# A change to a kernel

A Trainium2 kernel in raw Bass. Each change is traced through the code before it is run; then its result is given, and at the end why.

## The inputs

From the reference program:

~~~python
D_MODEL = 2048
BATCH = 1
SEQ = 512
DEPTH = 1
HG_WIDTH = 1024
HG_HEADS = 8
HG_HEAD_DIM = HG_WIDTH // HG_HEADS
HG_CHUNK = 32
RW_WIDTH = 1024
RW_HEAD_DIM = 64
RW_HEADS = RW_WIDTH // RW_HEAD_DIM
RW_DECAY_LORA = 64
RW_AAA_LORA = 64
RW_MV_LORA = 32
RW_GATE_LORA = 160
RW_SHIFT_WIDTH = 3 * RW_WIDTH + RW_DECAY_LORA + RW_AAA_LORA + RW_GATE_LORA
IN_WIDTH = 4 * HG_WIDTH + RW_SHIFT_WIDTH + 2 * D_MODEL
IN_SPLITS = (HG_WIDTH, 2 * HG_WIDTH, 3 * HG_WIDTH, 4 * HG_WIDTH,
             4 * HG_WIDTH + RW_SHIFT_WIDTH, 4 * HG_WIDTH + RW_SHIFT_WIDTH + D_MODEL)
RW_SPLITS = (RW_WIDTH, 2 * RW_WIDTH, 3 * RW_WIDTH, 3 * RW_WIDTH + RW_DECAY_LORA,
             3 * RW_WIDTH + RW_DECAY_LORA + RW_AAA_LORA)
N_GROUPS = 4
EXPERTS_PER_GROUP = 8
N_EXPERTS = N_GROUPS * EXPERTS_PER_GROUP
TOP_K_IN_GROUP = 2
D_EXPERT = 512
DISPATCH_BLOCK = 128
NORM_EPS = 1e-6
RW_GN_EPS = 64e-5
kernel_name = 'hybrid_hgrn2_rwkv7_hier_moe'
~~~

The reference program's inputs, by name, type and shape:

~~~text
x: float32 [1, 512, 2048]
norm_mix_w: float32 [1, 2048]
w_in: float32 [1, 2048, 11552]
hgrn_lb_raw: float32 [1, 1024]
hgrn_onorm_w: float32 [1, 128]
rw_mu: float32 [1, 3360]
rw_w0: float32 [1, 1024]
rw_w_up: float32 [1, 64, 1024]
rw_a0: float32 [1, 1024]
rw_a_up: float32 [1, 64, 1024]
rw_g_up: float32 [1, 160, 1024]
rw_k_k: float32 [1, 1024]
rw_k_a: float32 [1, 1024]
rw_r_k: float32 [1, 16, 64]
rw_ln_w: float32 [1, 1024]
rw_ln_b: float32 [1, 1024]
rw_v0: float32 [0, 1024]
rw_v_down: float32 [0, 1024, 32]
rw_v_up: float32 [0, 32, 1024]
w_branch_hg: float32 [1, 1024, 2048]
w_branch_rw: float32 [1, 1024, 2048]
w_out: float32 [1, 2048, 2048]
norm_ffn_w: float32 [1, 2048]
router_group_w: float32 [1, 2048, 4]
router_group_b: float32 [1, 4]
router_expert_w: float32 [1, 2048, 32]
router_expert_b: float32 [1, 32]
expert_w_gate: float32 [1, 32, 2048, 512]
expert_w_up: float32 [1, 32, 2048, 512]
expert_w_down: float32 [1, 32, 512, 2048]
final_norm_w: float32 [2048]
~~~

## The kernel

This version passes the check below. Parts that the changes do not touch are left out, as marked.

~~~python
from contextlib import ExitStack
import numpy as np
import concourse.bass as bass
from concourse import mybir
ALU = mybir.AluOpType
ACT = mybir.ActivationFunctionType
F32 = mybir.dt.float32
F32R = mybir.dt.float32r
BF16 = mybir.dt.bfloat16
I32 = mybir.dt.int32
U32 = mybir.dt.uint32
AX_X = mybir.AxisListType.X
P = 128
D = 2048
T = 512
KT = D // P
TT = T // P
WIDTH = 1024
HEADS = WIDTH // P
HG_CHUNK = 32
RW_CHUNK = 64
RW_COL = 4 * WIDTH
LORA_COL = RW_COL + 3 * WIDTH
GATE_COL = LORA_COL + 288
N_GROUPS, PER_GROUP = 4, 8
N_EXPERTS = N_GROUPS * PER_GROUP
D_EXPERT = 512
SLOTS = 64
MAX_BLOCKS = 2 * T // SLOTS + N_EXPERTS
HG_GATES = 2
MIN_BLOCKS = 2 * T // SLOTS
TABLE_BLOCKS = MAX_BLOCKS + 4
NOWHERE = 1 << 20
N_COLUMNS = MAX_BLOCKS + 4
NORM_EPS = 1e-6
GN_EPS = 64e-5
PASSES = 3
CONST = {n: i for i, n in enumerate(
    ["ident", "ones", "block64", "causal", "prefix", "ramp", "mask64", "lower_step1", "step2_step4", "step8_step16",
     "step32_ident"])}
ROWS = {}
for _n, _k in (("mu_r", 8), ("mu_k", 8), ("mu_v", 8), ("mu_wa", 1), ("mu_g1", 1), ("mu_g2", 1), ("w0", 8), ("a0", 8),
               ("k_k", 8), ("k_a", 8), ("r_k", 8), ("ln_w", 8), ("ln_b", 8), ("lb", 8), ("onorm", 1),
               ("norm_mix", 16), ("norm_ffn", 16)):
# ... lines 45 to 55 stand in the diff
    step = {m: (x >= m) & (x < 2 * m) & (s < t) for m in (1, 2, 4, 8, 16, 32)}
    c["mask64"] = np.concatenate([s < t, s <= t], 1)
    c["lower_step1"] = np.concatenate([s > t, step[1]], 1)
# ... lines 59 to 65 stand in the diff
        ctx.callback(self.clear)
    def clear(self):
        if self.sems:
            self.nc.clear_and_free_semaphores(self.sems)
            self.nc.all_engine_barrier()
    def sb(self, name, shape, dt=F32):
        return self.ctx.enter_context(self.nc.sbuf_tensor(name, shape, dt))
    def shared(self, *tiles):
        views = []
        for tile in tiles[:-1]:
            with ExitStack() as short:
                views.append(short.enter_context(self.nc.sbuf_tensor(*tile)))
        return views + [self.ctx.enter_context(self.nc.sbuf_tensor(*tiles[-1]))]
    def psum(self, name, shape, dt=F32):
        return self.ctx.enter_context(self.nc.psum_tensor(name, shape, dt))
    def sem(self, *names):
        s = [self.nc.alloc_semaphore(n) for n in names]
        self.sems += s
        return s[0] if len(s) == 1 else s
class Order:
    def __init__(self, eng, sem, base=0):
        self.eng, self.sem, self.base, self.n = eng, sem, base, 0
    def done(self, ins):
        self.n += 1
        ins.then_inc(self.sem, 1)
    def wait(self):
        self.eng.wait_ge(self.sem, self.base + self.n)
def wait_apart(eng, passed, sem, value):
    eng.wait_ge(sem, value)
    eng.sem_inc(passed, 1)
def product(pe, out, w_hi, w_lo, x_hi, x_lo, first, last):
    pe.matmul(out, w_hi, x_hi, start=first, stop=False, skip_group_check=True)
    pe.matmul(out, w_hi, x_lo, start=False, stop=False, skip_group_check=True)
    return pe.matmul(out, w_lo, x_hi, start=False, stop=last, skip_group_check=True)
def dense_pass(pe, out, ring, slot, x_hi, x_lo, n):
    k, which = n // PASSES, n % PASSES
    w = ring["lo"][slot] if which == 2 else ring["hi"][slot]
    x = x_lo if which == 1 else x_hi
    return pe.matmul(out, w[:, k, :], x[:, k, :], start=(n == 0), stop=(n == PASSES * KT - 1), skip_group_check=True)
def make_ring(mem, tag, sems, inner=(KT, P), depth=2):
    return {
        "raw": [mem.sb(f"{tag}_raw{s}", [P, *inner]) for s in range(depth)],
        "hi": [mem.sb(f"{tag}_hi{s}", [P, *inner], F32R) for s in range(depth)],
        "lo": [mem.sb(f"{tag}_lo{s}", [P, *inner], F32R) for s in range(depth)],
        "raw_in": [sems.sem(f"{tag}_raw_in{s}") for s in range(depth)],
        "hi_done": sems.sem(f"{tag}_hi_done"), "lo_done": sems.sem(f"{tag}_lo_done"),
        "unit_done": sems.sem(f"{tag}_unit_done"), "passed": sems.sem(f"{tag}_loads_passed"),
        "depth": depth,
    }
def ring_load(sp, ring, slot, m, src):
    wait_apart(sp, ring["passed"], ring["lo_done"], m + 1)
    sp.dma_start(ring["raw"][slot][:], src).then_inc(ring["raw_in"][slot], 16)
def ring_hi(act, ring, slot, m, turn):
    act.wait_ge(ring["raw_in"][slot], 16 * turn + 16)
    act.wait_ge(ring["unit_done"], m + 1)
    act.activation(ring["hi"][slot][:], ring["raw"][slot][:], ACT.Copy).then_inc(ring["hi_done"], 1)
def ring_lo(dve, ring, slot, m):
    dve.wait_ge(ring["hi_done"], m + 1)
    dve.tensor_tensor(ring["lo"][slot][:], ring["raw"][slot][:], ring["hi"][slot][:].bitcast(F32),
                      ALU.subtract).then_inc(ring["lo_done"], 1)
def ring_ready(pe, ring, m):
    pe.wait_ge(ring["lo_done"], m + 1 + ring["depth"])
def ring_used(eng, ring, m):
    eng.wait_ge(ring["unit_done"], m + 1 + ring["depth"])
def k_tiles(matrix):
    return matrix.rearrange("(k p) n -> p k n", p=P)
def phase_norm(nc, io, keep):
    with ExitStack() as ctx:
        mem = Memory(nc, ctx)
        x_sb = mem.sb("x_sb", [P, TT, D])
        sq = mem.sb("x_square", [P, D])
        rows = mem.sb("param_rows", [P, P])
        var, rstd, tmp = mem.sb("x_var", [P, TT]), mem.sb("x_rstd", [P, TT]), mem.sb("x_rstd_tmp", [P, TT])
        BANKS = 7
        tr = [mem.psum(f"x_tr{b}", [P, T]) for b in range(BANKS)]
        par_ps = mem.psum("param_ps", [P, P])
        x_in = [mem.sem(f"x_in{t}") for t in range(TT)]
        ring, w_first = keep["ring"], k_tiles(io["w_in"][0])
        rows_in, const_in, zeroed = mem.sem("rows_in", "const_in", "rows_zeroed")
        sq_done, ms_ready, act_o, dve_o = mem.sem("sq_done", "ms_ready", "norm_act_o", "norm_dve_o")
        scaled, turned, hi_done, lo_done = mem.sem("x_scaled", "x_turned", "xn_hi_done", "xn_lo_done")
        par_done, par_turned = mem.sem("par_done", "par_turned")
        block = ctx.enter_context(nc.Block(no_gpsimd_drain=True))
        @block.sync
        def _(sp):
            def load_x(t):
# ... lines 152 to 158 stand in the diff
                     (ROWS["mu_wa"][0], mu[24 * P:26 * P].rearrange("(a b) -> a b", b=P), 2),
                     (ROWS["mu_g2"][0], mu[26 * P - 96:26 * P + 32].rearrange("(a b) -> a b", b=P), 1)]
            for name, key in (("w0", "rw_w0"), ("a0", "rw_a0"), ("k_k", "rw_k_k"), ("k_a", "rw_k_a"),
                              ("ln_w", "rw_ln_w"), ("ln_b", "rw_ln_b"), ("lb", "hgrn_lb_raw"),
                              ("onorm", "hgrn_onorm_w"), ("norm_mix", "norm_mix_w"), ("norm_ffn", "norm_ffn_w")):
                lists.append((ROWS[name][0], io[key][0].rearrange("(a b) -> a b", b=P), ROWS[name][1]))
            lists.append((ROWS["r_k"][0], io["rw_r_k"][0].rearrange("(a c) d -> a (c d)", c=2), 8))
            for first, src, n in lists:
                sp.dma_start(rows[first:first + n, :], src).then_inc(rows_in, 16)
            load_x(2)
            load_x(3)
            for u, first in enumerate((WIDTH, 0)):
                sp.dma_start(ring["raw"][u][:], w_first[:, :, first:first + P]).then_inc(ring["raw_in"][u], 16)
        @block.scalar
        def _(act):
            order = Order(act, act_o)
            for t in range(TT):
                act.wait_ge(x_in[t], 16)
                if t:
                    order.wait()
                order.done(act.activation(sq[:], x_sb[:, t, :], ACT.Square, accum_out=var[:, t:t + 1]))
                act.wait_ge(ms_ready, t + 1)
                act.activation(tmp[:, t:t + 1], rstd[:, t:t + 1], ACT.Sqrt).then_inc(sq_done, 1)
            act.wait_ge(ring["raw_in"][0], 16)
            act.activation(ring["hi"][0][:], ring["raw"][0][:], ACT.Copy).then_inc(ring["hi_done"], 1)
            act.wait_ge(par_done, 1)
            for k in range(KT):
                act.wait_ge(turned, (TT - 1) * min(BANKS, KT) + k + 1 if k < BANKS else TT * k + TT)
                w = keep["par"][:, ROWS["norm_mix"][0] + k:ROWS["norm_mix"][0] + k + 1]
                act.activation(keep["xn_hi"][:, k, :], tr[k % BANKS][:], ACT.Copy, scale=w).then_inc(hi_done, 1)
        @block.vector
        def _(dve):
            order = Order(dve, dve_o)
            dve.memset(rows[:], 0.0).then_inc(zeroed, 1)
            def tile(t):
                c = slice(t, t + 1)
                dve.wait_ge(act_o, t + 1)
                dve.tensor_scalar(rstd[:, c], var[:, c], 1.0 / D, NORM_EPS, ALU.mult, ALU.add).then_inc(ms_ready, 1)
                dve.wait_ge(sq_done, t + 1)
                order.done(dve.reciprocal(var[:, c], tmp[:, c]))
                order.wait()
                order.done(dve.tensor_tensor(tmp[:, c], var[:, c], var[:, c], ALU.mult))
                order.wait()
                order.done(dve.tensor_tensor(tmp[:, c], tmp[:, c], rstd[:, c], ALU.mult))
                order.wait()
                order.done(dve.tensor_scalar(tmp[:, c], tmp[:, c], -0.5, 1.5, ALU.mult, ALU.add))
# ... lines 205 to 225 left out
        def _(pe):
            ident = keep["const"][:, CONST["ident"], :]
            pe.wait_ge(const_in, 16)
# ... lines 229 to 249 left out
def branch_params(dve, keep):
    made = Order(dve, keep["const_made"])
    made.done(dve.tensor_scalar(keep["one_ka"][:], keep["par"][:, ROWS["k_a"][0]:ROWS["k_a"][0] + 8], -1.0, 1.0,
# ... lines 253 to 255 left out
    made.done(dve.tensor_tensor(e, raw, raw, ALU.subtract))
    made.wait()
    made.done(dve.tensor_scalar(e, e, 1.0, None, ALU.add))
    made.wait()
    made.done(dve.reciprocal(one, e))
    made.wait()
    made.done(dve.tensor_tensor(one, one, e, ALU.mult))
    made.wait()
    made.done(dve.tensor_tensor(lb, one, one, ALU.subtract))
    made.wait()
    made.done(dve.tensor_scalar(rest, lb, -1.0, 1.0, ALU.mult, ALU.add))
    made.wait()
    keep["params_made"] = made.n
def phase_hgrn(nc, io, keep, block, sems):
# ... lines 270 to 274 left out
    with ExitStack() as ctx:
        mem = Memory(nc, ctx)
# ... lines 277 to 403 left out
        def _(dve):
# ... lines 405 to 408 left out
            mask = keep["const"][:, CONST["causal"], :].rearrange("p (a t) -> p a t", a=1).to_broadcast([P, TT, P])
# ... lines 410 to 468 left out
        def _(pe):
            pe.sem_inc(ring["unit_done"], 2)
            ident = keep["const"][:, CONST["ident"], :]
            def head(i, last):
# ... lines 473 to 528 left out
                pe.matmul(mn_ps[:], keep["const"][:, CONST["ones"], :], o_sq[:], start=True, stop=True).then_inc(mean_done, 1)
# ... lines 530 to 543 left out
def phase_rwkv(nc, io, keep, block, sems, early):
# ... lines 545 to 554 left out
    DECAY = float(np.exp(-0.5))
# ... lines 556 to 558 left out
    with ExitStack() as ctx:
        mem = Memory(nc, ctx)
# ... lines 561 to 605 left out
        keep.update(ring_before=BEFORE, rw_gate_stored=gate_stored, rw_gates=16 * (HG_GATES * (PAIRS - 1) + LAST_UNITS),
                    rw_last_y=last_y, rw_y_stored=y_stored)
# ... lines 608 to 776 left out
        def _(dve):
            const = lambda n, half: keep["const"][:, CONST[n], RW_CHUNK * half:RW_CHUNK * half + RW_CHUNK]
            eight = lambda a, n: a.rearrange("p (a t) -> p a t", a=1).to_broadcast([P, 8, n])
            mask = eight(keep["const"][:, CONST["mask64"], :], P)
            lower, step1, ident64 = (const(*c) for c in (("lower_step1", 0), ("lower_step1", 1), ("step32_ident", 1)))
            steps = [const(*c) for c in (("step2_step4", 0), ("step2_step4", 1), ("step8_step16", 0), ("step8_step16", 1),
# ... lines 783 to 935 left out
        def _(pe):
            ident = keep["const"][:, CONST["ident"], :]
            block64 = keep["const"][:, CONST["block64"], :]
# ... lines 939 to 1123 left out
        mem = Memory(nc, ctx)
# ... lines 1125 to 1137 left out
        keep.update(branch_parts=parts, h_squares_done=squares, h_ready=h_ready)
# ... lines 1139 to 1251 left out
            for f in range(2):
                branch(f, f, merge_slot(f), half)
            with pe.Fori(1, half) as j:
                for q in range(2):
                    f = 2 * j + q
                    ring_ready(pe, ring, BEFORE + f)
                    pe.wait_ge(parts, f - 1)
                    branch(f, q, merge_slot(q), 0)
            for j in range(N_OUT):
                out = banks[j % 2]
                for kq in range(4):
                    f = KT + 4 * j + kq
                    if j == 0:
                        pe.wait_ge(sum_lo, 4 * kq + 4)
                    ring_ready(pe, ring, BEFORE + f)
                    w_h, w_l = tile4(ring["hi"][merge_slot(f)]), tile4(ring["lo"][merge_slot(f)])
                    for t in range(TT):
                        if kq == 0 and j >= 2:
                            pe.wait_ge(h_ready, 4 * (j - 2) + t + 1)
                        s = slice(t * P, (t + 1) * P)
                        for k in range(4):
                            a, last = 4 * kq + k, kq == 3 and k == 3
                            pe.matmul(out[t], m_hi[:, a, s], w_h[:, k, :], start=(a == 0), stop=False, skip_group_check=True)
                            pe.matmul(out[t], m_hi[:, a, s], w_l[:, k, :], start=False, stop=False, skip_group_check=True)
                            mm = pe.matmul(out[t], m_lo[:, a, s], w_h[:, k, :], start=False, stop=last,
                                           skip_group_check=True)
                        if kq == 3:
                            mm.then_inc(group_done, 1)
                    if kq < 3:
                        mm.then_inc(ring["unit_done"], 1)
                    else:
                        pe.wait_ge(group_done, 4 * j + 4)
                        pe.sem_inc(ring["unit_done"], 1)
def expert_rows(io, key, e, n):
    w = io[key][0][e]
    return w[:, 4 * P * n:4 * P * (n + 1), :].rearrange("a (p j) c -> p (a j) c", j=4)
def load_pair(sp, io, keep, e, n):
    sp.dma_start(keep["w_gate"][n][:], expert_rows(io, "expert_w_gate", e, n)).then_inc(keep["pair_in"][n], 16)
    sp.dma_start(keep["w_up"][n][:], expert_rows(io, "expert_w_up", e, n)).then_inc(keep["pair_in"][n], 16)
def load_down(sp, io, keep, e, n):
    src = io["expert_w_down"][0][e, P * n:P * (n + 1), :].rearrange("a p c -> (a p) c")
    sp.dma_start(keep["w_down"][n][:], src).then_inc(keep["down_in"][n], 16)
def route_loads(sp, io, keep):
    pre, router_in = keep["pre"], keep["router_in"]
    sp.wait_ge(keep["branch_parts"], KT)
    for part, key in ((slice(0, N_GROUPS), "router_group"), (slice(N_GROUPS, N_GROUPS + N_EXPERTS), "router_expert")):
# ... lines 1298 to 1321 stand in the diff
    for n in range(2 * TT):
        made.done(ts(pre["value"][:, n:n + 1], place, float(T * (n // TT) + P * (n % TT) + 1), None, ALU.add))
# ... lines 1324 to 1334 stand in the diff
def moe_words():
    class Count:
        def __init__(self):
            self.words = 0
        def sb(self, name, shape, dt=F32):
            self.words += -(-int(np.prod(shape[1:])) // 32) * 32
            return np.empty(shape, np.uint8)
    count = Count()
    moe_tiles(count, {})
    return count.words
def moe_tiles(mem, keep):
    n_logits = N_GROUPS + N_EXPERTS
    keep["w_final"] = mem.sb("final_norm_rows", [P, D])
    pre = {"w_router": mem.sb("w_router", [P, KT, n_logits]), "bias": mem.sb("router_bias", [P, n_logits]),
           "w_perm": mem.sb("w_ffn_norm", [P, KT]), "fold": mem.sb("rt_fold", [P, n_logits]),
           "lg_t": mem.sb("logits_t", [P, T]), "ones_e": mem.sb("rt_ones_e", [P, N_EXPERTS]),
           "limits": mem.sb("rt_limits", [P, PER_GROUP]), "ramp_late": mem.sb("rt_ramp_late", [P, PER_GROUP]),
# ... lines 1352 to 1358 stand in the diff
    keep["tok_table"], keep["row_table"] = (mem.sb(n, [SLOTS, N_COLUMNS], U32) for n in ("tok_table", "row_table"))
    for k in ("gate", "up"):
        keep["w_" + k] = [mem.sb(f"ex_w_{k}{n}", [P, 4, D_EXPERT]) for n in range(4)]
    keep["w_down"] = [mem.sb(f"ex_w_down{n}", [P, D]) for n in range(D_EXPERT // P)]
    both = mem.sb("y_rows", [P, D])
    keep["y_rows"] = [both[SLOTS * s:SLOTS * s + SLOTS, :] for s in range(2)]
def phase_route(nc, io, keep, block, mem, sems):
    NL = N_GROUPS + N_EXPERTS
    PG, E = PER_GROUP, N_EXPERTS
    TC = 2 * TT
    h, xg = keep["h"], keep["xg"]
    bank = keep["banks"]
    pre = keep["pre"]
    w_r, bias, fold, lg_t, ones_e, limits, ramp_late, from_middle, evens, value, empty, ceiling, slots, expert_slot = (pre[n] for n in (
        "w_router", "bias", "fold", "lg_t", "ones_e", "limits", "ramp_late", "from_middle", "evens", "value", "empty", "ceiling",
        "slots", "expert_slot"))
    no_token = pre["no_token"]
    of_first, in_first = mem.sb("rt_of_first", [P, TT, P]), mem.sb("rt_in_first", [P, TT, 2])
    first_f, first_tok = mem.sb("rt_first_f", [SLOTS, 1]), mem.sb("rt_first_tok", [SLOTS, 1], U32)
    rs_slot = [mem.sb(f"rs_slot{s}", [P, 1]) for s in range(2)]
    rs_table = mem.sb("rs_table", [P, N_COLUMNS])
    rs_choice = mem.sb("rt_rs_choice", [P, 2, TT])
    keep["first_tok"] = first_tok
    keep.update(rs_slot=rs_slot, rs_table=rs_table)
    h_t = [mem.sb(f"h_t{s}", [P, T]) for s in range(4)]
    var, rstd, tmp = (mem.sb("h_" + n, [P, TT]) for n in ("var", "rstd", "rstd_tmp"))
    lg = mem.sb("logits", [P, TT, NL])
    one = lambda n: mem.sb("rt_" + n, [P, TT, 1])
    eight = lambda n: mem.sb("rt_" + n, [P, TT, PG])
    gmax, gsum, p_group, best, second, ratio, first_at, denom = (one(n) for n in (
        "gmax", "gsum", "p_group", "best", "second", "ratio", "first_at", "denom"))
    eq, sel_g, cand, el, sel1, sel2 = (eight(n) for n in ("eq", "sel_g", "cand", "el", "sel1", "sel2"))
    part = mem.sb("rt_part", [P, TT, N_GROUPS, PG])
    m = [mem.sb(f"rt_m{c}", [P, TT, N_GROUPS, PG]) for c in range(2)]
    m12, slot_e, late_e = (mem.sb("rt_" + n, [P, TT, E]) for n in ("m12", "slot_e", "late_e"))
    from_first = pre["from_first"]
    prod = mem.sb("rt_prod", [P, 2, TT, E])
    blocks, ends, start = (mem.sb("rt_" + n, [P, E]) for n in ("blocks", "ends", "start"))
    slot_f, in_block, at_block = (mem.sb("rt_" + n, [P, TC]) for n in ("slot_f", "in_block", "at_block"))
    over = mem.sb("rt_over", [P, E, PG])
    of_slot, of_block = mem.sb("rt_of_slot", [P, TC, P]), mem.sb("rt_of_block", [P, TC, 2, N_COLUMNS])
    row_f, none_f, wrap_f = (mem.sb("rt_" + n, [SLOTS, N_COLUMNS]) for n in ("row_f", "none_f", "wrap_f"))
    is_past, of_expert = mem.sb("rt_is_past", [P, E]), mem.sb("rt_of_expert", [P, 1])
    pairs, total = mem.sb("rt_pairs", [P, MAX_BLOCKS // 2]), mem.sb("rt_total", [P, 1])
    turn_ps = [bank[n][:] for n in (2, 3, 4, 5)]
    lgt_ps, lg_ps = bank[0], bank[1][:, 0:TT * NL].rearrange("p (t n) -> p t n", n=NL)
    rank_ps = bank[6][:, 0:(TT + 1) * E].rearrange("p (t e) -> p t e", e=E)
    tables_ps, expert_ps = bank[7][:, 0:2 * N_COLUMNS], bank[1][0:1, 256:256 + P]
    table_ps, rs_ps, first_ps = tables_ps[0:SLOTS, 0:N_COLUMNS], tables_ps[:, N_COLUMNS:2 * N_COLUMNS], bank[0][:, 0:2]
# ... lines 1408 to 1413 left out
    after = lambda eng, name: eng.wait_ge(dve_o, at[name])
# ... lines 1415 to 1419 left out
    ramp = keep["const"][:, CONST["ramp"], :]
    place = ramp[:, P - 1:P]
    @block.sync
    def _(sp):
# ... lines 1424 to 1428 left out
        sp.dma_start(keep["w_final"][:], io["final_norm_w"].rearrange("(a d) -> a d", a=1).to_broadcast([P, D])
                     ).then_inc(keep["router_in"], 16)
    @block.vector
    def _(dve):
        order = Order(dve, dve_o)
        tt, ts, stt = dve.tensor_tensor, dve.tensor_scalar, dve.scalar_tensor_tensor
        def step(ins):
            order.done(ins)
            order.wait()
# ... lines 1438 to 1448 left out
        mark("var", ts(rstd[:], var[:], 1.0 / D, NORM_EPS, ALU.mult, ALU.add))
# ... lines 1450 to 1454 left out
        step(ts(tmp[:], tmp[:], -0.5, 1.5, ALU.mult, ALU.add))
# ... lines 1456 to 1463 left out
        for t in range(TT):
            last = stt(lg[:, t, :], lg_ps[:, t, :], rstd[:, t:t + 1], bias[:], ALU.mult, ALU.add)
# ... lines 1466 to 1469 left out
        ramp4 = lambda n: ramp[:, 0:n].rearrange("p (a g) -> p a g", a=1).to_broadcast([P, TT, n])
        late4 = lambda n: ramp_late[:, 0:n].rearrange("p (a g) -> p a g", a=1).to_broadcast([P, TT, n])
        def choose(sel, values, top, n):
            step(dve.tensor_reduce(top[:], values, AX_X, ALU.max))
            step(tt(eq[:, :, 0:n], values, bc(top[:], n), ALU.is_equal))
            step(stt(eq[:, :, 0:n], eq[:, :, 0:n], -float(P), late4(n), ALU.mult, ALU.add))
            step(dve.tensor_reduce(first_at[:], eq[:, :, 0:n], AX_X, ALU.min))
            step(tt(sel[:, :, 0:n], ramp4(n), bc(first_at[:], n), ALU.is_equal))
        groups = lg[:, :, 0:N_GROUPS]
        by_group = lambda a: a.rearrange("p t (a e) -> p t a e", a=1).to_broadcast([P, TT, N_GROUPS, PG])
        group_mask = sel_g[:, :, 0:N_GROUPS].rearrange("p t (g a) -> p t g a", a=1).to_broadcast([P, TT, N_GROUPS, PG])
        choose(sel_g, groups, gmax, N_GROUPS)
        step(tt(part[:], lg[:, :, N_GROUPS:NL].rearrange("p t (g e) -> p t g e", e=PG), group_mask, ALU.mult))
        step(dve.tensor_reduce(el[:], part[:].rearrange("p t g e -> p t e g"), AX_X, ALU.add))
        choose(sel1, el[:], best, PG)
        order.done(tt(m[0][:], by_group(sel1[:]), group_mask, ALU.mult))
        step(stt(cand[:], sel1[:], -3.0e38, el[:], ALU.mult, ALU.add))
        choose(sel2, cand[:], second, PG)
        step(tt(m[1][:], by_group(sel2[:]), group_mask, ALU.mult))
        flat = lambda a: a[:].rearrange("p t g e -> p t (g e)")
        mark("mask", tt(m12[:], flat(m[0]), flat(m[1]), ALU.add))
        order.wait()
        for c in range(2):
            order.done(dve.tensor_copy(rs_choice[:, c, :], rstd[:]))
        order.done(tt(in_first[:, :, 0], m12[:, :, 0], value[:, 0:TT], ALU.mult))
        order.done(tt(in_first[:, :, 1], m12[:, :, 0], rstd[:], ALU.mult))
        dve.wait_ge(pe_done, RANK_DONE)
        mark("first", tt(of_first[:], rank_ps[:, 0:TT, 0:1].to_broadcast([P, TT, P]),
                         slots[:].rearrange("p (a s) -> p a s", a=1).to_broadcast([P, TT, P]), ALU.is_equal))
        step(tt(over[:], rank_ps[:, TT, :].rearrange("p (e a) -> p e a", a=1).to_broadcast([P, E, PG]),
                limits[:].rearrange("p (a g) -> p a g", a=1).to_broadcast([P, E, PG]), ALU.is_gt))
        step(dve.tensor_reduce(blocks[:], over[:], AX_X, ALU.add))
        dve.wait_ge(pe_done, FIRST_DONE)
        order.done(dve.tensor_copy(rs_slot[0][:], first_ps[:, 1:2]))
        step(ts(first_f[:], first_ps[0:SLOTS, 0:1], 0.0, no_token[:], ALU.is_equal, ALU.mult))
        mark("first_tokens", stt(first_tok[:], first_ps[0:SLOTS, 0:1], -1.0, first_f[:], ALU.add, ALU.add))
        step(dve.tensor_tensor_scan(ends[:], ones_e[:], blocks[:], 0.0, ALU.mult, ALU.add))
        order.done(tt(pairs[:], ends[:, E - 1:E].to_broadcast([P, MAX_BLOCKS // 2]), evens[:], ALU.is_gt))
        step(stt(start[:], ends[:], float(E - 1), blocks[:], ALU.add, ALU.subtract))
        step(dve.tensor_reduce(total[:], pairs[:], AX_X, ALU.add))
        mark("n_blocks", ts(keep["n_blocks"][:], total[0:1, :], 2.0, float(E), ALU.mult, ALU.add))
        step(stt(start[:], start[:], float(SLOTS), expert_slot[:], ALU.mult, ALU.subtract))
        all_t = lambda a: a[:].rearrange("p (a e) -> p a e", a=1).to_broadcast([P, TT, E])
        step(stt(late_e[:], rank_ps[:, 0:TT, :], float(SLOTS), all_t(start), ALU.is_ge, ALU.mult))
        step(tt(late_e[:], late_e[:], all_t(from_first), ALU.add))
        step(tt(slot_e[:], late_e[:], rank_ps[:, 0:TT, :], ALU.add))
        for c in range(2):
            order.done(tt(prod[:, c], flat(m[c]), slot_e[:], ALU.mult))
        order.wait()
        step(dve.tensor_reduce(slot_f[:], prod[:].rearrange("p c t e -> p (c t) e"), AX_X, ALU.add))
# ... lines 1520 to 1525 stand in the diff
        step(tt(of_block[:, :, 1, :], wide(at_block, N_COLUMNS), along(ramp[:, 0:N_COLUMNS], N_COLUMNS), ALU.is_equal))
        order.done(tt(of_block[:, :, 0, :], of_block[:, :, 1, :], wide(value, N_COLUMNS), ALU.mult))
        order.wait()
        mark("hot", tt(of_block[:, :, 1, :], of_block[:, :, 1, :], rs_choice[:].rearrange("p c (t a) -> p (c t) a", a=1).to_broadcast(
            [P, TC, N_COLUMNS]), ALU.mult))
        step(ts(is_past[:], ends[:], place, None, ALU.is_le))
        step(dve.tensor_reduce(of_expert[:], is_past[:], AX_X, ALU.add))
        mark("past", ts(of_expert[:], of_expert[:], float(E - 1), None, ALU.min))
        keep["route_order"] = order
    def rest(dve):
        order = keep["route_order"]
        tt, ts, stt = dve.tensor_tensor, dve.tensor_scalar, dve.scalar_tensor_tensor
        def step(ins):
            order.done(ins)
            order.wait()
        def mark(name, ins):
            order.done(ins)
            at[name] = order.n
# ... lines 1544 to 1552 stand in the diff
        mark("rows", dve.tensor_copy(keep["row_table"][:], row_f[:]))
        order.done(dve.tensor_copy(keep["blk_expert"][:, 0:1], ramp[0:1, E - 1:E]))
        dve.wait_ge(pe_done, EXPERT_DONE)
        mark("blocks", dve.tensor_copy(keep["blk_expert"][:, 1:MAX_BLOCKS - E + 2], expert_ps[:, 0:MAX_BLOCKS - E + 1]))
        mark("ratio", tt(ratio[:], second[:], best[:], ALU.subtract))
        mark("groups", tt(cand[:, :, 0:N_GROUPS], groups, bc(gmax[:], N_GROUPS), ALU.subtract))
        dve.wait_ge(act_done, EXP_RATIO_DONE)
        step(ts(denom[:], gsum[:], 1.0, None, ALU.add))
        step(dve.reciprocal(denom[:], denom[:]))
        dve.wait_ge(act_done, EXP_GROUPS_DONE)
        step(dve.tensor_reduce(best[:], cand[:, :, 0:N_GROUPS], AX_X, ALU.add))
        step(dve.reciprocal(p_group[:], best[:]))
        wts = keep["weights"]
        step(tt(wts[:, 0, :], p_group[:, :, 0], denom[:, :, 0], ALU.mult))
        step(tt(wts[:, 1, :], wts[:, 0, :], gsum[:, :, 0], ALU.mult))
    @block.gpsimd
    def _(pool):
        pool.wait_ge(keep["branch_parts"], KT)
        pool.memset(lg_t[:], 0.0).then_inc(zero_ready, 1)
        pool.wait_ge(zero_ready, 1)
        pool.memset(keep["xg_both"][:], 0.0).then_inc(zero_ready, 1)
        pool.wait_ge(keep["hn_stored"], 16 * TT)
    @block.scalar
    def _(act):
        def copy(k):
            act.wait_ge(turned, k + 1)
            if k >= 4:
                act.wait_ge(lgt_done, k // 2 - 1)
            act.activation(h_t[k % 4][:], turn_ps[k % 4], ACT.Copy).then_inc(h_t_ready, 1)
        copy(0)
        after(act, "var")
        act.activation(tmp[:], rstd[:], ACT.Sqrt).then_inc(act_done, 1)
        for k in range(2, KT, 2):
            copy(k)
        act.wait_ge(zero_ready, 2)
        act.wait_ge(lgt_done, KT // 2)
        act.activation(lg_t[low, :], lgt_ps[low, :], ACT.Copy).then_inc(lgt_read, 1)
    def exps(act):
        after(act, "ratio")
        act.activation(gsum[:], ratio[:], ACT.Exp).then_inc(act_done, 1)
        after(act, "groups")
        act.activation(cand[:, :, 0:N_GROUPS], cand[:, :, 0:N_GROUPS], ACT.Exp).then_inc(act_done, 1)
    @block.tensor
    def _(pe):
        ident, ones = keep["const"][:, CONST["ident"], :], keep["const"][:, CONST["ones"], :]
        h_ready = keep["h_ready"]
# ... lines 1599 to 1630 left out
        pe.matmul(rank_ps[:, 0:TT, :], keep["const"][:, CONST["prefix"], :], m12[:], start=True, stop=False,
# ... lines 1632 to 1640 left out
    def tables(pe):
        ident = keep["const"][:, CONST["ident"], :]
# ... lines 1643 to 1648 left out
def phase_experts(nc, io, keep, block, mem, sems):
# ... lines 1650 to 1653 left out
    idx, y_idx = ([mem.sb(f"ex_{n}{s}", [SLOTS, 1], U32) for s in range(2)] for n in ("idx", "y_idx"))
    xg, y_sb, w_perm, bank = keep["xg"], keep["y_rows"], keep["pre"]["w_perm"], keep["banks"]
    x_t = [mem.sb(f"ex_xt_sb{s}", [P, KT, SLOTS]) for s in range(2)]
    sig, h_sb = (mem.sb("ex_" + n, [P, D_EXPERT]) for n in ("sig_gate", "h"))
    act_g = sig
    h_t = mem.sb("ex_ht_sb", [P, DC, SLOTS])
    by_slot = lambda b: b[:].rearrange("p (k s) -> p k s", s=SLOTS)
    gate_up, down_ps, x_ps, h_ps = bank[4], [bank[0], bank[1]], [by_slot(bank[2]), by_slot(bank[3])], by_slot(bank[5])[:, 0:DC, :]
    low, high = slice(0, SLOTS), slice(SLOTS, P)
    rs = keep["rs_slot"]
    unit_used = sems.sem("ex_unit_used")
    idx_ready, y_idx_ready, y_stored, y_free, loads_passed = sems.sem("ex_idx_ready", "ex_y_idx_ready", "ex_y_stored",
                                                                     "ex_y_free", "ex_loads_passed")
    x_in = sems.sem("ex_x_in0", "ex_x_in1")
    x_turned, x_ready, product_done, sig_ready, gated, h_done, h_turned, h_ready, down_done, y_read = sems.sem(
        "ex_x_turned", "ex_x_ready", "ex_product_done", "ex_sig_ready", "ex_gated", "ex_h_done", "ex_h_turned",
        "ex_h_ready", "ex_down_done", "ex_y_read")
    def blocks(eng):
        eng.wait_ge(keep["route_steps"], keep["route_at"]["n_blocks"])
        return eng.value_load(keep["n_blocks"][:], min_val=N_EXPERTS, max_val=MAX_BLOCKS)
    @block.vector
    def _(dve):
        def x_copy(s, turned):
            for g in range(2):
                dve.wait_ge(x_turned, turned + g + 1)
                scale = w_perm[:, 8 * g:8 * g + 8].rearrange("p (k a) -> p k a", a=1).to_broadcast([P, 8, SLOTS])
                dve.tensor_tensor(x_t[s][:, 8 * g:8 * g + 8, :], x_ps[g], scale, ALU.mult).then_inc(x_ready, 1)
        x_copy(0, 0)
        keep["route_rest"](dve)
        n_blocks = blocks(dve)
        dve.wait_ge(keep["route_steps"], keep["route_at"]["tokens"])
        with dve.Fori(0, n_blocks, 2) as i:
            for u in range(2):
                b = i + u
                dve.wait_ge(sig_ready, b + 1)
                dve.scalar_tensor_tensor(act_g[high, :], gate_up[low, :], rs[u][low, :], sig[low, :], ALU.mult,
                                         ALU.mult).then_inc(gated, 1)
                dve.wait_ge(gated, b + 1)
                dve.scalar_tensor_tensor(h_sb[high, :], gate_up[high, :], rs[u][high, :], act_g[high, :], ALU.mult,
                                         ALU.mult).then_inc(h_done, 1)
                dve.tensor_copy(rs[(u + 1) % 2][:], keep["rs_table"][:, bass.ds(b + 1, 1)])
                x_copy((u + 1) % 2, 2 * b + 2)
    @block.sync
    def _(sp):
        def load(b, e):
            for n in range(PAIRS):
                wait_apart(sp, loads_passed, unit_used, UNITS * b + UNITS + n + 1)
                load_pair(sp, io, keep, e, n)
            for n in range(DC):
                wait_apart(sp, loads_passed, unit_used, UNITS * b + UNITS + PAIRS + n + 1)
                load_down(sp, io, keep, e, n)
        with sp.Fori(1, N_EXPERTS - 1) as b:
            load(b, bass.ds(b, 1))
        n_blocks = blocks(sp)
        sp.wait_ge(keep["route_steps"], keep["route_at"]["blocks"])
# ... lines 1709 to 1715 stand in the diff
            pool.indirect_dma_start(xg[s], None, io["hn"], bass.IndirectOffsetOnAxis(ap=rows, axis=0),
                                    bounds_check=T - 1, oob_is_err=False).then_inc(x_in[s], 16)
        pool.wait_ge(keep["route_steps"], keep["route_at"]["first_tokens"])
        fetch(0, keep["first_tok"][:])
        pool.wait_ge(keep["route_steps"], keep["route_at"]["tokens"])
        fetch(1, keep["tok_table"][:, 1:2])
        pool.wait_ge(keep["route_steps"], keep["route_at"]["rows"])
        n_blocks = blocks(pool)
        with pool.Fori(0, n_blocks, 2) as i:
            for u in range(2):
                b = i + u
                wait_apart(pool, keep["pool_waits"], x_turned, 2 * b + 2)
                pool.tensor_copy(idx[u][:], keep["tok_table"][:, bass.ds(b + 2, 1)]).then_inc(idx_ready, 1)
                wait_apart(pool, keep["pool_waits"], idx_ready, b + 1)
                fetch(u, idx[u][:])
                pool.tensor_copy(y_idx[u][:], keep["row_table"][:, bass.ds(b, 1)]).then_inc(y_idx_ready, 1)
                wait_apart(pool, keep["pool_waits"], y_idx_ready, b + 1)
                wait_apart(pool, keep["pool_waits"], y_read, 4 * b + 8)
                pool.indirect_dma_start(io["ys"], bass.IndirectOffsetOnAxis(ap=y_idx[u][:], axis=0), y_sb[u], None,
                                        bounds_check=2 * T, oob_is_err=False).then_inc(y_stored, 16)
                wait_apart(pool, y_free, y_stored, 16 * b + 16)
    @block.scalar
    def _(act):
        keep["route_exps"](act)
        n_blocks = blocks(act)
        act.sem_inc(y_free, 2)
        with act.Fori(0, n_blocks, 2) as i:
            for u in range(2):
                b = i + u
                act.wait_ge(product_done, b + 1)
                act.activation(sig[low, :], gate_up[low, :], ACT.Sigmoid, scale=rs[u][low, :]).then_inc(sig_ready, 1)
                act.wait_ge(h_turned, b + 1)
                act.activation(h_t[:], h_ps, ACT.Copy).then_inc(h_ready, 1)
                act.wait_ge(y_free, b + 1)
                for c in range(2):
                    act.wait_ge(down_done, 2 * b + c + 1)
                    for k, part in enumerate((low, high)):
                        f = HALF_D * k + D_EXPERT * c
                        act.activation(y_sb[u][:, f:f + D_EXPERT], down_ps[c][part, :], ACT.Copy).then_inc(y_read, 1)
    @block.tensor
    def _(pe):
        ident = keep["const"][low, CONST["ident"], low]
        ident_high = keep["const"][high, CONST["ident"], high]
        n_blocks = blocks(pe)
        pe.sem_inc(unit_used, 2 * UNITS)
# ... lines 1761 to 1816 left out
        mem = Memory(nc, ctx)
# ... lines 1818 to 1849 left out
            def step(ins):
                order.done(ins)
                order.wait()
# ... lines 1853 to 1878 left out
def phase_trunk(nc, io, keep, trunk):
    with ExitStack() as ctx:
        mem, tiles = Memory(nc, ctx), Memory(nc, trunk)
# ... lines 1882 to 1884 left out
        for n in ("router_in", "router_ready", "const_made", "zero_ready"):
# ... lines 1886 to 1911 left out
def build(nc, io):
    with ExitStack() as ctx:
        mem = Memory(nc, ctx)
        keep = {
            "const": mem.sb("const", [P, len(CONST), P]), "par": mem.sb("par", [P, P]), "one_ka": mem.sb("one_minus_k_a", [P, HEADS]),
# ... lines 1917 to 1937 left out
def tensors(nc, arrays):
    io = {n: nc.dram_tensor(f"in_{n}_dram", a.shape, mybir.dt.from_np(a.dtype), kind="ExternalInput").ap()
          for n, a in arrays.items()}
    io["out"] = nc.dram_tensor("out_0_dram", (1, T, D), F32, kind="ExternalOutput").ap()
    for n, shape, dt in (("gate", (2 * KT, P, T), F32), ("y_hg", (HEADS, P, T), F32), ("y_rw", (HEADS, P, T), F32),
                         ("hn", (T, D), F32), ("slot_tok", (TABLE_BLOCKS * SLOTS, 1), U32),
                         ("ys", ((MAX_BLOCKS + 2) * SLOTS, D), F32)):
        io[n] = nc.dram_tensor(f"scratch_{n}", shape, dt).ap()
    return io
def kernel(**inputs):
# ... lines 1948 to 1950 left out
    arrays = {n: np.ascontiguousarray(inputs[n]) for n in _INS}
    arrays["square_constants"] = square_constants()
# ... lines 1953 to 1955 left out
~~~

## The check

Each version is built for the chip and then run in the instruction-level simulator with its race detector on. The run must end, and the outputs must be finite and agree with the reference within bounds. A version can fail by a data race, a semaphore race, a deadlock, NaN or inf, wrong values, a read of memory that it has not written, or a refusal by the build. The simulator fills memory that was never written with NaN and refuses most reads of bytes that still belong to an earlier tile.

## Change 1, to the kernel above

~~~diff
--- before.py
+++ after.py
@@ -45,11 +45,15 @@
     ROWS[_n] = (sum(k for _, k in ROWS.values()), _k)
 N_ROWS = sum(k for _, k in ROWS.values())
 assert N_ROWS <= P
+def slot_of_place():
+    return np.arange(SLOTS) % 16 + 16 * ((np.arange(SLOTS) % 4 + np.arange(SLOTS) // 16) % 4)
 def square_constants():
     s, t = np.arange(P)[:, None], np.arange(P)[None, :]
     x = s ^ t
     c = {"ident": s == t, "ones": s >= 0, "block64": (x < 64), "causal": s <= t, "prefix": s < t,
          "ramp": np.where(t == P - 1, s, t)}
+    place = np.argsort(slot_of_place())
+    places = np.where(t < SLOTS, place[t % SLOTS], place[s % SLOTS])
     c["ones"] = np.broadcast_to(c["ones"], (P, P))
     s, t = s % 64, np.arange(64)[None, :]
     x = s ^ t
@@ -59,7 +63,7 @@
     c["step2_step4"] = np.concatenate([step[2], step[4]], 1)
     c["step8_step16"] = np.concatenate([step[8], step[16]], 1)
     c["step32_ident"] = np.concatenate([step[32], s == t], 1)
-    return np.ascontiguousarray(np.stack([c[n] for n in CONST], 1).astype(np.float32))
+    return np.ascontiguousarray(np.stack([c[n] for n in CONST] + [places], 1).astype(np.float32))
 class Memory:
     def __init__(self, nc, ctx):
         self.nc, self.ctx, self.sems = nc, ctx, []
@@ -152,7 +156,7 @@
                 sp.dma_start(x_sb[:, t, :], io["x"][0, t * P:(t + 1) * P, :]).then_inc(x_in[t], 16)
             load_x(0)
             load_x(1)
-            sp.dma_start(keep["const"][:], io["square_constants"]).then_inc(const_in, 16)
+            sp.dma_start(keep["const"][:], io["square_constants"][:, 0:len(CONST), :]).then_inc(const_in, 16)
             sp.wait_ge(zeroed, 1)
             mu = io["rw_mu"][0]
             lists = [(ROWS["mu_r"][0], mu[0:24 * P].rearrange("(a b) -> a b", b=P), 24),
@@ -1298,24 +1302,23 @@
         sp.dma_start(pre["w_router"][:, :, part], k_tiles(io[key + "_w"][0])).then_inc(router_in, 16)
         n = part.stop - part.start
         sp.dma_start(pre["bias"][:, part], io[key + "_b"].to_broadcast([P, n])).then_inc(router_in, 16)
+    sp.dma_start(pre["places"][:], io["square_constants"][:, len(CONST), :]).then_inc(router_in, 16)
     sp.dma_start(pre["w_perm"][:].rearrange("p (n j) -> p n j", j=4),
                  io["norm_ffn_w"].rearrange("a (n p j) -> p (a n) j", p=P, j=4)).then_inc(router_in, 16)
 def route_consts(dve, keep):
     pre, made = keep["pre"], Order(dve, keep["const_made"], keep["params_made"])
     ramp, ident = keep["const"][:, CONST["ramp"], :], keep["const"][:, CONST["ident"], :]
     place, ts = ramp[:, P - 1:P], dve.tensor_scalar
-    spread = lambda a, how: a.rearrange(how, a=SLOTS // 16)
+    places = pre["places"]
     n_logits = N_GROUPS + N_EXPERTS
+    dve.wait_ge(keep["router_in"], 16 * 6)
     made.done(dve.tensor_tensor(pre["fold"][:], ident[:, 0:n_logits], ident[:, P // 2:P // 2 + n_logits], ALU.add))
     made.done(dve.memset(pre["ones_e"][:], 1.0))
     made.done(ts(pre["limits"][:], ramp[:, 0:PER_GROUP], float(SLOTS), None, ALU.mult))
     made.done(ts(pre["ramp_late"][:], ramp[:, 0:PER_GROUP], float(P), None, ALU.add))
-    for s in range(2):
-        made.done(ts(spread(pre["from_middle"][:, SLOTS * s:SLOTS * s + SLOTS], "p (b a) -> p b a"), spread(ramp[:, 0:SLOTS], "p (a b) -> p b a"),
-                     -(SLOTS - 1) / 2.0, None, ALU.add))
-    for s in range(2):
-        made.done(ts(spread(pre["slots"][:, SLOTS * s:SLOTS * s + SLOTS], "p (b a) -> p b a"), spread(ramp[:, 0:SLOTS], "p (a b) -> p b a"),
-                     1.0, None, ALU.mult))
+    for n in range(2):
+        made.done(ts(pre["from_middle"][:, SLOTS * n:SLOTS * n + SLOTS], places[:, 0:SLOTS], -(SLOTS - 1) / 2.0, None, ALU.add))
+    made.done(ts(pre["slots"][:, SLOTS * n:SLOTS * n + SLOTS], places[:, 0:SLOTS], 1.0, None, ALU.mult))
     made.done(ts(pre["expert_slot"][:], ramp[:, 0:N_EXPERTS], float(SLOTS), None, ALU.mult))
     made.done(ts(pre["from_first"][:], ramp[:, 0:N_EXPERTS], float(SLOTS), -(SLOTS - 1) / 2.0, ALU.mult, ALU.add))
     made.done(ts(pre["evens"][:], ramp[:, 0:MAX_BLOCKS // 2], 2.0, None, ALU.mult))
@@ -1324,11 +1327,12 @@
     made.wait()
     made.done(dve.memset(pre["limits"][:, 0:1], float(4 * T)))
     row0 = ident[0:SLOTS, 0:1]
-    made.done(ts(pre["empty"][:], row0, float(2 * T - NOWHERE), float(NOWHERE + 1), ALU.mult, ALU.add))
+    made.done(dve.tensor_tensor(pre["at_start"][:], ramp[0:SLOTS, 0:N_COLUMNS], places[0:SLOTS, SLOTS:SLOTS + N_COLUMNS], ALU.is_equal))
+    made.wait()
+    made.done(ts(pre["empty"][:], pre["at_start"][:], float(2 * T - NOWHERE), float(NOWHERE + 1), ALU.mult, ALU.add))
     made.done(ts(pre["no_token"][:], row0, float(T - NOWHERE), float(NOWHERE + 1), ALU.mult, ALU.add))
-    made.done(ts(pre["ceiling"][:], row0, float(2 * T - 1 - NOWHERE), float(NOWHERE), ALU.mult, ALU.add))
+    made.done(ts(pre["ceiling"][:], pre["at_start"][:], float(2 * T - 1 - NOWHERE), float(NOWHERE), ALU.mult, ALU.add))
     made.wait()
-    dve.wait_ge(keep["router_in"], 16 * 5)
     w = keep["par"][:, ROWS["norm_ffn"][0]:ROWS["norm_ffn"][0] + KT].rearrange("p (k a) -> p k a", a=1)
     dve.tensor_tensor(pre["w_router"][:], pre["w_router"][:], w.to_broadcast([P, KT, n_logits]),
                       ALU.mult).then_inc(keep["router_ready"], 1)
@@ -1352,7 +1356,8 @@
            "from_middle": mem.sb("rt_from_middle", [P, P]), "evens": mem.sb("rt_evens", [P, MAX_BLOCKS // 2]), "value": mem.sb("rt_value", [P, 2 * TT]),
            "slots": mem.sb("rt_slots", [P, P]), "no_token": mem.sb("rt_no_token", [SLOTS, 1]), "expert_slot": mem.sb("rt_expert_slot", [P, N_EXPERTS]),
            "from_first": mem.sb("rt_from_first", [P, N_EXPERTS]),
-           "empty": mem.sb("rt_empty", [SLOTS, 1]), "ceiling": mem.sb("rt_ceiling", [SLOTS, 1])}
+           "places": mem.sb("rt_places", [P, P]), "at_start": mem.sb("rt_at_start", [SLOTS, N_COLUMNS]),
+           "empty": mem.sb("rt_empty", [SLOTS, N_COLUMNS]), "ceiling": mem.sb("rt_ceiling", [SLOTS, N_COLUMNS])}
     keep["pre"] = pre
     both = mem.sb("ex_x", [P, D])
     keep["xg_both"], keep["xg"] = both, [both[SLOTS * s:SLOTS * s + SLOTS, :] for s in range(2)]
@@ -1520,6 +1525,9 @@
         step(ts(at_block[:], slot_f[:], 1.0 / SLOTS, float(3 << 22), ALU.mult, ALU.add))
         step(ts(at_block[:], at_block[:], -float(3 << 22), None, ALU.add))
         step(stt(in_block[:], at_block[:], -float(SLOTS), slot_f[:], ALU.mult, ALU.add))
+        step(tt(in_block[:], in_block[:], at_block[:], ALU.add))
+        step(ts(slot_f[:], in_block[:], SLOTS / 2.0, -float(SLOTS), ALU.is_ge, ALU.mult))
+        step(tt(in_block[:], in_block[:], slot_f[:], ALU.add))
         wide = lambda a, n: a[:].rearrange("p (c a) -> p c a", a=1).to_broadcast([P, TC, n])
         along = lambda a, n: a.rearrange("p (a n) -> p a n", a=1).to_broadcast([P, TC, n])
         order.done(tt(of_slot[:], wide(in_block, P), along(from_middle[:], P), ALU.is_equal))
@@ -1544,9 +1552,9 @@
         bc = lambda a, n: a.to_broadcast([P, TT, n])
         groups = lg[:, :, 0:N_GROUPS]
         dve.wait_ge(pe_done, TABLE_DONE)
-        step(ts(none_f[:], table_ps, 0.0, empty[:], ALU.is_equal, ALU.mult))
+        step(stt(none_f[:], table_ps, 0.0, empty[:], ALU.is_equal, ALU.mult))
         step(stt(row_f[:], table_ps, -1.0, none_f[:], ALU.add, ALU.add))
-        step(ts(none_f[:], row_f[:], ceiling[:], None, ALU.min))
+        step(tt(none_f[:], row_f[:], ceiling[:], ALU.min))
         step(ts(wrap_f[:], none_f[:], float(T), float(T), ALU.is_ge, ALU.mult))
         order.done(dve.tensor_copy(rs_table[:], rs_ps))
         mark("tokens", tt(keep["tok_table"][:], none_f[:], wrap_f[:], ALU.subtract))
@@ -1709,7 +1717,7 @@
         with sp.Fori(N_EXPERTS - 1, n_blocks) as b:
             load(b, bass.ds(sp.value_load(keep["blk_expert"][0:1, bass.ds(b - (N_EXPERTS - 1), 1)], min_val=0,
                                           max_val=N_EXPERTS - 1), 1))
-        sp.wait_ge(keep["router_in"], 16 * 6)
+        sp.wait_ge(keep["router_in"], 16 * 7)
     @block.gpsimd
     def _(pool):
         def fetch(s, rows):
~~~

### Trace

1. The diff, hunk by hunk.
 - `square_constants` gains `places`, an extra plane at index `len(CONST)`, built from `slot_of_place`.
 - The load of `keep["const"]` is cut to planes `0:len(CONST)`.
 - `route_loads` adds a DMA into `pre["places"]`, incrementing `router_in` by 16.
 - `route_consts` moves its wait to the front at 16 * 6, and rewrites the fills of `from_middle` and `slots`. It adds `at_start` and widens `empty` and `ceiling`.
 - `moe_tiles` adds `places` [128,128] and `at_start` [64,52], with `empty` and `ceiling` now [64,52].
 - The route's vector code rotates `in_block` by `at_block`, reusing `slot_f`.
 - `rest` uses `stt` and `tt` for the widened tiles.
 - The final SP wait becomes 16 * 7.

2. Host constant. Does `places` have the right shape? At that line `s` is [128,1] and `t` is [1,128], because they are rebound only afterwards. `place[t % SLOTS]` is [1,128] and `place[s % SLOTS]` is [128,1], so `np.where` gives [128,128]. The stack has 11 + 1 = 12 planes. The const DMA takes 11, matching its tile, and the new DMA takes plane 11 as [128,128]. Columns 0..63 hold the slot number of each place; columns 64..127 hold the partition's own slot number. Is `slot_of_place` a permutation? The low 16 residue is kept, and for a fixed residue the quarter index (p%4 + p//16)%4 runs over all four values. It is one, so `argsort` is its inverse.

3. Semaphore `router_in`. Increments in `route_loads`: two for `w_router`, two for `bias`, one for `places`, one for `w_perm`, six in all, or 96. The vector wait is 16 * 6 = 96. `w_final` brings it to 112, and the SP wait is 16 * 7 = 112. Could the `w_final` DMA fill the count of 96 early? Formerly the count was 5 * 16 = 80 with `w_final` as a sixth, so the same question existed. The Trainium skill's DMA page warns that two DMAs in flight on one semaphore can satisfy a partial count. The `w_final` issue is in the route's SP block, whose lines before it are left out; whether it can overlap is not printed.

4. The earlier wait. Can moving it create a cycle? The old wait for five loads was inside the same function, so everything the vector queue does after `route_consts` was already behind it. Only the `made` steps of this function move behind the wait. The loads wait for `branch_parts` at 16, and no printed producer of `branch_parts` waits on these particular `const_made` counts. That closes on printed lines. The wait also covers the reads of `places`, whose bytes arrive with the full 96.

5. `const_made` count. Old fills: two `from_middle` and two `slots`, four. New fills, read by indentation: two `from_middle` and one `slots`, three. `at_start` adds one, so the total is unchanged. `Order` counts itself in any case. The fact that `slots` is filled once leads to the next step.

6. The fill of `slots`. The loop is
 `for n in range(2):`
 `made.done(ts(pre["from_middle"][:, SLOTS * n:SLOTS * n + SLOTS], ...`
 and the next line, at the outer indentation,
 `made.done(ts(pre["slots"][:, SLOTS * n:SLOTS * n + SLOTS], places[:, 0:SLOTS], 1.0, ...`.
 Trip n=0 writes `from_middle` columns 0..63; trip n=1 writes 64..127. After the loop n is 1, so the `slots` line writes only columns 64..127. The tile is `mem.sb("rt_slots", [P, P])`, 128 columns. Who writes columns 0..63? The removed loop with `for s in range(2)` did both halves. After the `slots` line, `route_consts` writes `expert_slot`, `from_first`, `evens`, `value`, `limits`, `at_start`, `empty`, `no_token`, `ceiling` and `w_router`, none of them `slots`.

7. Who reads columns 0..63? In the route's vector block: `mark("first", tt(of_first[:], rank_ps[:, 0:TT, 0:1].to_broadcast([P, TT, P]), slots[:].rearrange("p (a s) -> p a s", a=1).to_broadcast([P, TT, P]), ALU.is_equal))`. The operand is the full `slots[:]`, columns 0..127 on all 128 partitions. The first 64 columns were never written under this tile's name; they are either never written at all or left from a trunk tile that occupied the bytes before. Could a shared view supply them? `rt_slots` is a plain `mem.sb`, not `shared`. The read is unconditional, on every schedule. Even with NaN there, `is_equal` would yield 0, so it would not necessarily show as NaN, but the read itself is of unwritten memory. Its product feeds the first gather: `first_ps[0:SLOTS, 0:1]` would see no token in block 0, so values would be wrong as well, later.

8. Rotation arithmetic. `in_block` lies in -31.5..31.5 and `at_block` in 0..47. The largest sum is 78.5; `is_ge` against 32.0 gives 1, times -64, result 14.5. The value 31.5 with block 0 stays, and 31.5 with block 1 is 32.5, going to -31.5. One wrap is enough. Slot 0 of block b moves to slot b mod 64, and `at_start` marks where column b equals the partition's slot. Block 0 is not rotated, matching `slots` and `no_token` on row 0, since `slot_of_place()[0]` is 0. Each new vector step is followed by a wait through `step`.

9. Operand shapes in `rest`. `stt(none_f[:], table_ps, 0.0, empty[:], ...)` has [64,52] throughout with one PSUM tensor, which the Trainium skill's PSUM page permits for VectorE. `tt(none_f[:], row_f[:], ceiling[:], ALU.min)` is all SBUF from partition 0. The `at_start` inputs `ramp[0:64, 0:52]` and `places[0:64, 64:116]` also start at partition 0 and stay in bounds. `at_start` is followed by `made.wait()` before `empty` and `ceiling` read it. These close.

10. Space. `places` adds 128 words, `at_start` 64, and `empty` and `ceiling` 32 each after rounding to 32 words: 256 words, 1 KiB per partition. `moe_words` counts the same tiles. The total cannot be formed from the printed lines.

11. Weighing. Counts, shapes and the rotation hold. The half-filled `slots` is certain on every schedule and is met at the "first" comparison, before any table or output exists. Wrong tokens in block 0 would be only a later consequence. The forecast is a failure at a read of bytes never written under `rt_slots`.

Verdict before the run: it reads memory that it has not written, or goes out of bounds (chance of passing: 3 in 100).

### Result

The version read memory that it had not written, or went out of bounds.

~~~text
RuntimeError: Attempt to read data for sbuf tensor rt_slots (id: 27) accessed memory that's potentially conflicting with
  - y_lo (line 82, 
~~~

## Trying a fix

Step 6 found this fault, and step 7 its reader. The message, cut after "y_lo (line 82, ", names `rt_slots`: columns 0 to 63 of it were never written, and their bytes still belong to the earlier tile `y_lo`. The repair must fill both halves, so the `slots` line goes inside `for n in range(2)`.

~~~diff
--- before.py
+++ after.py
@@ -1319,5 +1319,5 @@
     for n in range(2):
         made.done(ts(pre["from_middle"][:, SLOTS * n:SLOTS * n + SLOTS], places[:, 0:SLOTS], -(SLOTS - 1) / 2.0, None, ALU.add))
-    made.done(ts(pre["slots"][:, SLOTS * n:SLOTS * n + SLOTS], places[:, 0:SLOTS], 1.0, None, ALU.mult))
+        made.done(ts(pre["slots"][:, SLOTS * n:SLOTS * n + SLOTS], places[:, 0:SLOTS], 1.0, None, ALU.mult))
     made.done(ts(pre["expert_slot"][:], ramp[:, 0:N_EXPERTS], float(SLOTS), None, ALU.mult))
     made.done(ts(pre["from_first"][:], ramp[:, 0:N_EXPERTS], float(SLOTS), -(SLOTS - 1) / 2.0, ALU.mult, ALU.add))
~~~

With the line in the loop, trips 0 and 1 write columns 0 to 63 and 64 to 127, all that the "first" comparison reads. `Order` counts the one added step itself, and no tile grows. The risk left is a fault that the first one hid: a `const_made` target in a left-out line, or the block order in `of_slot`. The rotation and the count of 96 on `router_in` held in the trace, so a pass is likely. Chance of passing: 88 in 100.

The patched version passed the check.

The pass confirms that both halves of `rt_slots` are now written before the "first" comparison; the patched version was not run on a chip. The patch cures the fault and gives up nothing of the change. "The rotation and the count of 96 on `router_in` held in the trace" says too much: step 3 left open whether `w_final` can fill that count early. The risk named in a left-out `const_made` target was a guess.

## Why change 1 failed

The rule is the check's own: most reads of bytes that still belong to an earlier tile are refused, and the "first" comparison's read of `slots[:]` is one of them. Before the change, the `slots` fill had its own `for s in range(2):`, which covered both halves. A chip would be harmed too (not run): half of `of_first` would come from comparing `rank_ps` with leftover bytes, and `first_tok` and `rs_slot[0]` come from `first_ps`, likely its product.

The trace in hindsight. The forecast was right. Steps 6 and 7 decided it and hold. Step 2 has one description backwards by the code's own names: `place` is the `argsort` of `slot_of_place()`, so columns 0..63 of `places` hold the place of each slot and columns 64..127 the place of the partition's slot; the permutation is not its own inverse. Step 8's "the partition's slot" carries the same mix-up. The forecast rests on neither. Step 7 offered never-written bytes or a trunk tile's; the message names an earlier tile. Its `is_equal` on NaN yielding 0, and "no token in block 0", are guesses: nothing printed supports the first, and the matmul behind the second is left out. Step 3 left open whether `w_final` can fill the 96 early. The patched version keeps that wait; its pass shows no objection from the check, but does not settle the chip.

To carry over. When a rewrite of fill loops merges or drops a loop header, evaluate the loop variable at each remaining slice and compare the columns written with the full extent of every later read of that tile.
